# A change to a kernel

A Trainium2 kernel in Tile. Each change is traced through the code before it is run; then its result is given, and at the end why.

## The inputs

From the reference program:

~~~python
D_MODEL = 1024
BATCH = 1
SEQ = 256
DEPTH = 2
GRID_W = 64
CTX_LEN = 256
EPS = 1e-6
ROPE_THETA = 10000.0
Q_BLOCK = 128
FOURIER_WIDTH = D_MODEL // 4
FOURIER_GROUPS = 4
FOURIER_GROUP_DIM = FOURIER_WIDTH // FOURIER_GROUPS
DIFF_WIDTH = D_MODEL - FOURIER_WIDTH
DIFF_HEAD_DIM = 64
DIFF_V_DIM = 2 * DIFF_HEAD_DIM
DIFF_HEADS = DIFF_WIDTH // DIFF_V_DIM
IN_WIDTH_EVEN = 3 * DIFF_WIDTH + FOURIER_WIDTH
ATTN_SCALE = DIFF_HEAD_DIM ** -0.5
LAMBDA_STD = 0.1
CONV_WIDTH = 31
D_FF = -(-8 * D_MODEL // (3 * 256)) * 256
N_A_LAYERS = DEPTH // 2
N_B_LAYERS = DEPTH - N_A_LAYERS
D_RNN = D_MODEL
RG_HEADS = 4
RG_BLOCK = D_RNN // RG_HEADS
CONV_W = 4
RG_C = 8.0
HEAD_DIM = 128
N_HEADS = D_MODEL // HEAD_DIM
D_ATT = N_HEADS * HEAD_DIM
MOBA_BLOCK = 256
MOBA_TOPK = 3
Q_CHUNK = 16
NEG_INF = -1e30
_drawn_inputs = setup_inputs
def setup_inputs(seed=0):
    out = dict(first_inputs(seed))
    for name, value in second_inputs(seed + 1).items():
        if name != "x":
            out[name + "_2"] = value
    return out
def setup_inputs(seed=0):
    import zlib
    import numpy as np
    out = dict(_drawn_inputs(seed))
    spreads = {}
    factors = {'ev_lambda_q2': 8.0,
     'od_pw1_b': 8.0,
     'od_dw_b': 6.042,
     'od_ln_g': 3.55,
     'od_ln_b': 7.726,
     'od_pw2_b': 5.187,
     'norm_g_2': 5.685,
     'rg_conv_b_2': 7.574,
     'rg_b_a_2': 8.0,
     'rg_b_x_2': 8.0,
     'kv_norm_g_2': 8.0,
     'kv_mod_b_2': 8.0,
     'final_norm_g_2': 2.795}
    for name, (base, spread) in spreads.items():
        noise = np.random.default_rng([zlib.crc32(name.encode()), seed]).standard_normal(out[name].shape)
        drawn = base * np.exp(spread * noise) if base else spread * noise
        out[name] = jnp.asarray(drawn.astype(out[name].dtype))
    for name, factor in factors.items():
        out[name] = (out[name] * factor).astype(out[name].dtype)
    return out
~~~

## The kernel

This version passes the check below. Parts that the changes do not touch are left out, as marked.

~~~python
import math
from contextlib import ExitStack, contextmanager
import numpy as np
import concourse.bacc as bacc
import concourse.bass as bass
import concourse.tile as tile
from concourse import mybir
from concourse.bass_utils import run_bass_kernel_spmd
F32 = mybir.dt.float32
F32R = mybir.dt.float32r
AF = mybir.ActivationFunctionType
OP = mybir.AluOpType
AX = mybir.AxisListType
D = 1024
KT = 8
S = 256
FF = 2816
NF = FF // 256
EPS = 1e-6
HD = 6
TAPS = 31
HALO = TAPS // 2
# ... lines 23 to 37 left out
def _constants():
# ... lines 39 to 60 left out
    sc = np.zeros((128, 128), np.float32)
# ... lines 62 to 72 left out
    cb = np.concatenate([perm, cos, sin, ct, st, cc, sc, one_col], axis=1)
# ... lines 74 to 76 left out
NCB = 1984
# ... lines 78 to 84 left out
class Weights:
    RAW = 3
    def __init__(self, rawp, hlp, load, split):
        self.rawp, self.load_, self.split_ = rawp, load, split
        self.slots = [("h", hlp)] * 5
        self.chunks, self.raws, self.halves, self.held = [], {}, {}, []
        self.loaded = self.done = self.used = 0
    def add(self, kind, src):
        self.chunks.append((kind, src))
    def load(self, n=1):
        while n and self.loaded < min(len(self.chunks), self.done // 2 + self.RAW):
            raw = self.rawp.tile([128, 2048], F32, name="raw", tag="raw")
# ... lines 97 to 100 left out
    def ahead(self, n=9):
        while n and self.slots and self.done < 2 * self.loaded:
            c, j = divmod(self.done, 2)
            kind = self.chunks[c][0]
            raw = self.raws[c]
# ... lines 106 to 111 left out
            hi, lo = [slot[1].tile([128, a, 1024 // a], F32R, name=slot[0] + t, tag=slot[0] + t) for t in ("hi", "lo")]
# ... lines 113 to 119 left out
    def get(self, n=1):
        self.slots += self.held
        self.load(self.RAW)
        self.ahead()
        out = [self.halves.pop(self.used + i) for i in range(n)]
        self.held = [x[2] for x in out]
        self.used += n
        return [x[:2] for x in out]
def body(ctx, tc, A):
    nc = tc.nc
    V, ACT, G, SP, PE = nc.vector, nc.scalar, nc.gpsimd, nc.sync, nc.tensor
    ET = mybir.EngineType
    ctx.enter_context(tc.manual_schedule(engines={ET.PE, ET.SP}))
    consts = ctx.enter_context(tc.tile_pool(name="consts", bufs=1))
    rawp = ctx.enter_context(tc.tile_pool(name="rawp", bufs=3))
    hlp = ctx.enter_context(tc.tile_pool(name="hlp", bufs=5))
    mvp = ctx.enter_context(tc.tile_pool(name="mvp", bufs=3))
    wk = ctx.enter_context(tc.tile_pool(name="wk", bufs=2))
    psm = ctx.enter_context(tc.tile_pool(name="psm", bufs=3, space=bass.MemoryType.PSUM))
    psa = ctx.enter_context(tc.tile_pool(name="psa", bufs=4, space=bass.MemoryType.PSUM))
    psv = ctx.enter_context(tc.tile_pool(name="psv", bufs=1, space=bass.MemoryType.PSUM))
# ... lines 141 to 144 left out
    xT = consts.tile([128, KT, S], F32, name="xT")
# ... lines 146 to 149 left out
    def cview(name):
        o, n = COLS[name]
        return cols[:, o:o + n]
# ... lines 153 to 157 left out
    eps = consts.tile([128, 1], F32, name="eps")
# ... lines 159 to 161 left out
    def mm_tile():
        return psm.tile([128, 512], F32, name="mm", tag="mm")
    def acc_tile():
        return psa.tile([128, 512], F32, name="acc", tag="acc")
    def tmp(name="t", w=256, pool=None, bufs=2):
        return (pool or wk).tile([128, w], F32, name=name, tag=f"{name}{w}", bufs=bufs)
    sc = consts.tile([128, 24], F32, name="sc")
# ... lines 169 to 174 left out
    class mv:
# ... lines 176 to 178 left out
        tiles = {}
        acc = None
# ... lines 181 to 229 left out
    def mod(name):
        if SEG[name] not in mv.ready:
            flush()
        assert SEG[name] in mv.ready, name
        return mods[:, SEG[name]]
    def pump(n):
        for _ in range(n):
            w, s, q = mv_next("pe")
            if q == 0:
                flush()
                mv.ps = psv.tile([128, 256], F32, name="mvps", tag="mvps")
            o = 0 if s < 12 else 16
            for kk in range(2):
                k = 2 * q + kk
                st = st0[:, k] if s < 2 else sc[:, o + k:o + k + 1].to_broadcast([128, 32])
                for g in range(4):
                    PE.matmul(mv.ps[32 * g:32 * g + 32], st, w[:, kk, 256 * g:256 * g + 256],
                              start=(k == 0), stop=(k == KT - 1), skip_group_check=True, tile_position=(0, 32 * g))
            mv_done()
            if q == 3:
                ps = mv.ps
                mv.todo.append(lambda: mv_finish(s, ps))
    def dve_tick(n):
        for _ in range(n):
            if mv.used >= len(mv.chunks) or mv.chunks[mv.used][0] != "dve":
                return
            w, s, q = mv_next("dve")
            kk, half = divmod(mv.op, 2)
            k = 2 * q + kk
            o = 0 if s < 12 else 16
            c = sc[:, o + k:o + k + 1]
            cs = slice(512 * half, 512 * half + 512)
            if k == 0 and half == 0:
                flush()
                mv.acc = mv.accp()
            with later():
                if k == 0:
                    V.tensor_scalar(mv.acc[:, cs], w[:, kk, cs], c, None, op0=OP.mult)
                else:
                    V.scalar_tensor_tensor(out=mv.acc[:, cs], in0=w[:, kk, cs], scalar=c, in1=mv.acc[:, cs],
                                           op0=OP.mult, op1=OP.add)
            mv.op = (mv.op + 1) % 4
            if mv.op == 0:
                mv_done()
                if q == 3:
                    def sums(acc=mv.acc, s=s):
                        ps = psv.tile([128, 256], F32, name="mvps", tag="mvps")
                        for g in range(4):
                            PE.matmul(ps[32 * g:32 * g + 32], ones[:, 0:32], acc[:, 256 * g:256 * g + 256],
                                      start=True, stop=True, skip_group_check=True, tile_position=(0, 32 * g))
                        mv_finish(s, ps)
                    mv.todo += [lambda: None] * mv.lag + [sums]
    crit = []
    @contextmanager
    def later():
        with ExitStack() as st:
            for i in crit:
                st.enter_context(tc.issue_after(i))
            yield
    def gain(name, scale, g):
        t = consts.tile([128, KT], F32, name=name)
        V.scalar_tensor_tensor(out=t, in0=scale, scalar=1.0, in1=g, op0=OP.add, op1=OP.mult)
        return t
# ... lines 293 to 299 left out
    W = Weights(rawp, hlp, load, split)
# ... lines 301 to 306 left out
    def add_ffn(l):
        for f in range(NF + 1):
            if f < NF:
                W.add("cols", A[f"w13_{l}"][2 * f])
                W.add("cols", A[f"w13_{l}"][2 * f + 1])
            if f:
                W.add("down", A[f"w2_{l}"][f - 1])
    add_ffn(0)
    for name, n in (("pw1", 8), ("pw2", 4)):
        for c in range(n):
            W.add("cols", A[name][c])
    add_ffn(1)
    for c in range(4):
        W.add("cols", A["rg_w_in"][c])
    W.add("cols", A["rg_w_a"])
    W.add("cols", A["rg_w_x"])
    for c in range(4):
        W.add("cols", A["rg_w_in"][4 + c])
    for c in range(4):
        W.add("cols", A["rg_w_out"][c])
    for c in range(4):
        W.add("cols", A["w_k"][c])
    for c in range(4):
        W.add("cols", A["att_w_in"][c])
    for c in range(4):
        W.add("rows", A["w_v"][c])
        W.add("cols", A["att_w_in"][4 + c])
    for c in range(4):
# ... lines 335 to 341 stand in the diff
        PE.matmul(ps, hi[:, k], rl, start=False, stop=False, skip_group_check=True)
        PE.matmul(ps, lo[:, k], rh, start=False, stop=last, skip_group_check=True)
    def mm3(pss, whls, xhl, ks=range(KT), xs=None, bank=1, before=None):
        n = len(ks)
        for i, k in enumerate(ks):
            if before:
                before(k)
            for b, (ps, whl) in enumerate(zip(pss, whls)):
                mm3k(ps, whl, xhl, k, k, i == 0 and b % bank == 0, i == n - 1, xs)
    def hilo(hi, lo, t, bias=None):
        if bias is None:
            a = ACT.activation(hi, t, AF.Copy)
            b = V.tensor_tensor(out=lo, in0=t, in1=hi, op=OP.subtract)
        else:
# ... lines 356 to 363 stand in the diff
            crit.clear()
            pss = [(acc_tile() if n + i < (4 if before else 3) else mm_tile())[:, 0:256] for i in range(m)]
            mm3(pss, ws, hl, ks, before=before if n == 0 else None)
            for i in range(m):
                evac(n + i, pss[i])
                if hook:
                    hook(n + i)
            tick()
            n += m
    class Sums:
        def __init__(self, n=1, dve=0, weights=None, to=None):
            self.ps = mm_tile()
            self.n, self.pend, self.count, self.at, self.dve, self.acc = n, [], 0, 0, dve, None
            self.w, self.to = weights, to
        def add(self, *ts):
            if self.count < self.dve:
                if self.acc is None:
                    self.acc = ts
                else:
                    to = self.acc if self.to is None else self.to
                    for o, a, t in zip(to, self.acc, ts):
                        V.tensor_tensor(out=o, in0=a, in1=t, op=OP.add)
                    self.acc = to
                if self.count == self.dve - 1:
                    self.pend.append(self.acc)
            else:
                self.pend.append(ts)
            self.count += 1
        def square(self, x):
            sq = tmp("sa", bufs=2) if self.count == 0 and self.dve else tmp("sq", bufs=4)
            ACT.activation(sq, x, AF.Square)
            self.add(sq)
        def pe(self):
            last = KT - max(self.dve - 1, 0) - 1
            for ts in self.pend:
                for i, t in enumerate(ts):
                    for j in range(2):
                        o = self.ps[:, 2 * i + j:2 * i + j + 1] if self.w is None else self.ps[:, j:j + 3:2]
                        r = onesd[:, 0:1] if self.w is None else self.w[:, self.at]
                        PE.matmul(o, t[:, 128 * j:128 * j + 128], r,
# ... lines 404 to 415 stand in the diff
        return wk.tile([128, n], F32, name="sm", tag=f"sm{n}", bufs=4)
# ... lines 417 to 465 stand in the diff
                first = f == 0 and j == 0
                fin = last and j == 1
                gh, gl = ghl[0][:, j], ghl[1][:, j]
                PE.matmul(o, hi[:, n], gh, start=(first and n % 2 == 0), stop=False, skip_group_check=True)
                PE.matmul(o, hi[:, n], gl, start=False, stop=False, skip_group_check=True)
                PE.matmul(o, lo[:, n], gh, start=False, stop=fin, skip_group_check=True)
                if last and i % 4 == 3:
                    sums.pe()
# ... lines 474 to 479 stand in the diff
            gl = fp.tile([128, 2, 256], F32R, name="gl", tag="gl", bufs=2)
            def evac(j, ps):
                s = tmp("fs")
                ACT.activation(s, ps[:, 0:256], AF.Silu)
                g = tmp("fg")
# ... lines 485 to 496 stand in the diff
                crit.clear()
            else:
                for j in range(2):
                    ws = W.get(2)
                    ps = mm_tile()
                    mm3([ps[:, 0:256]], ws[0:1], hl)
                    mm3([ps[:, 256:512]], ws[1:2], hl)
                    evac(j, ps)
                    tick()
                    hook()
            if f == NF - 1:
                preload(AF.Sqrt)
            if prev is not None:
                down(*prev)
# ... lines 511 to 528 stand in the diff
            G.dma_start(fw[r:r + 64, g // 2, r:r + 64], A["fw"][g])
        G.memset(qz, 0.0)
        cT = vsb.rearrange("p a b -> p (a b)")[:, 0:2048].rearrange("p (k s) -> p k s", k=KT)
        xr = ksb[:, 2:6].rearrange("p a b -> p (a b)").rearrange("p (k s) -> p k s", k=KT)
        SP.dma_start(cT, A["cT"])
        mv_load()
        sx, sx2 = Sums(1, KT), Sums(1, KT)
        for k in range(KT):
            sx.square(xT[:, k])
        rx = rstd(sx)
        for k in range(KT):
            sx2.square(cT[:, k])
        pump(1)
        rc = rstd(sx2, 1)
        pump(1)
        with ExitStack() as p0:
            cxp = p0.enter_context(tc.tile_pool(name="cxp", bufs=1))
            hh = cxp.tile([128, KT, 512], F32R, name="h0hi")
            hl_ = cxp.tile([128, KT, 512], F32R, name="h0lo")
            pump(1)
            flush()
            gx = gain("gx", mod("a0.sc1"), cview("mix_g0"))
            gc = gain("gc", modc[:, 1], cview("mix_g0"))
            for k in range(KT):
                V.scalar_tensor_tensor(out=cT[:, k], in0=cT[:, k], scalar=gc[:, k:k + 1], in1=rc,
                                       op0=OP.mult, op1=OP.mult)
                V.scalar_tensor_tensor(out=xr[:, k], in0=xT[:, k], scalar=gx[:, k:k + 1], in1=rx,
# ... lines 556 to 564 left out
            lam = l0.tile([128, 1], F32, name="lam")
            V.scalar_tensor_tensor(out=lam, in0=le[:, 0:1], scalar=0.2, in1=le[:, 1:2], op0=OP.add, op1=OP.subtract)
# ... lines 567 to 573 left out
            lmb = cview("rg_lambda")
            ACT.activation(e, lmb, AF.Abs)
            ACT.activation(e, e, AF.Exp, scale=-1.0)
            V.tensor_scalar(z, e, 2.0, None, op0=OP.add)
            V.reciprocal(z, z)
# ... lines 579 to 584 left out
            V.tensor_tensor(out=pz, in0=pz, in1=z, op=OP.mult)
            V.tensor_scalar(sp4, lmb, -4.0, 0.0, op0=OP.mult, op1=OP.max)
            V.scalar_tensor_tensor(out=sp4, in0=pz, scalar=8.0, in1=sp4, op0=OP.mult, op1=OP.add)
            V.tensor_scalar(nsp4, sp4, -1.0, None, op0=OP.mult)
            V.tensor_scalar(sp2, sp4, 0.5, None, op0=OP.mult)
            hb = consts.tile([128, 2, 8], F32, name="hb")
# ... lines 591 to 597 stand in the diff
            for k in range(KT):
                if k == 1:
                    W.ahead(2)
                hilo(hh[:, k, 0:256], hl_[:, k, 0:256], cT[:, k], modc[:, 0, k:k + 1])
                crit[:] = hilo(hh[:, k, 256:512], hl_[:, k, 256:512], xr[:, k], shx[:, k:k + 1])
            vacc = cxp.tile([128, 1024], F32, name="vacc")
            mv.accp = lambda: vacc
            def rope(src, outs):
                pr = mm_tile()[:, 0:256]
                PE.matmul(pr, cbv("perm"), src, start=True, stop=True)
                t1 = tmp("rp1", pool=cxp)
                V.tensor_tensor(out=t1, in0=src, in1=cbv("cos"), op=OP.mult)
                t2 = tmp("rp2", pool=cxp, bufs=1)
# ... lines 611 to 617 left out
            pk = [mm_tile(), mm_tile()]
            mm3(pk, W.get(2), (hh, hl_))
            crit.clear()
            for h in range(HD):
# ... lines 622 to 633 left out
            for h in range(HD):
                ps = mm_tile()[:, 0:256]
                mm3([ps], W.get(1), (hh, hl_), xs=slice(256, 512))
                ropes()
                kr = tmp("kr", pool=cxp)
                ACT.activation(kr, ps, AF.Copy)
                pend.append((kr, [(0, 64, qz[0:64, h, 0]), (64, 128, qz[64:128, h, 1])]))
                tick()
                dve_tick(2)
            def rows(ws, tb, hh, hl_):
                ps = mm_tile()[:, 0:256]
                ts = slice(128 * tb, 128 * tb + 128)
                for k in range(KT):
                    hi, lo = ws[k // 4]
                    PE.matmul(ps, hh[:, k, ts], hi[:, k % 4], start=(k == 0), stop=False)
                    PE.matmul(ps, hh[:, k, ts], lo[:, k % 4], start=False, stop=False)
                    PE.matmul(ps, hl_[:, k, ts], hi[:, k % 4], start=False, stop=(k == KT - 1))
                return ps
            for c in range(4):
                ws = W.get(2)
                for tb in (range(4) if c < 3 else range(2, 4)):
                    ps = rows(ws, tb, hh, hl_)
                    ropes()
                    if c < 3:
                        ACT.activation(vsb[:, tb, 256 * c:256 * c + 256], ps, AF.Copy)
                    else:
                        ACT.activation(fsb[:, tb - 2], ps, AF.Copy)
                    tick()
                    dve_tick(2)
# ... lines 663 to 670 stand in the diff
            pss = psv.tile([128, 256], F32, name="mvps", tag="mvps")[0:32]
            sg = at.tile([128, 1], F32, name="sg", tag="sg", bufs=1)
            V.tensor_scalar(sg, col("subln_g"), 0.8, None, op0=OP.mult)
            half = {}
            aTs = {}
            def scores(i):
# ... lines 677 to 679 left out
                for c in range(2):
                    sp_ = acc_tile()
                    PE.matmul(sp_, qz[:, h, c, 128 * qb:128 * qb + 128], ksb[:, h], start=True, stop=True)
                    V.tensor_reduce(out=s[:, c:c + 1], in_=sp_, axis=AX.X, op=OP.max)
                    V.tensor_scalar(s[:, 2 + c:3 + c], s[:, c:c + 1], -0.125, None, op0=OP.mult)
                    ACT.activation(p[:, c], sp_, AF.Exp, bias=s[:, 2 + c:3 + c], scale=0.125,
                                   accum_out=s[:, 4 + c:5 + c])
                half[i] = (p, s)
            def combine(i):
                p, s = half[i]
                V.reciprocal(s[:, 6:8], s[:, 4:6])
                V.tensor_scalar(s[:, 7:8], s[:, 7:8], lam, None, op0=OP.mult)
                V.tensor_scalar(p[:, 1], p[:, 1], s[:, 7:8], None, op0=OP.mult)
                V.scalar_tensor_tensor(out=p[:, 0], in0=p[:, 0], scalar=s[:, 6:7], in1=p[:, 1],
                                       op0=OP.mult, op1=OP.subtract)
            def turn(i):
                h, qb = divmod(i, 2)
                p, _ = half.pop(i)
# ... lines 698 to 731 left out
            def channels(cbk):
# ... lines 733 to 736 left out
                ACT.activation(zs, pz, AF.Copy)
                pzs.append(zs)
            def groups(cbk):
                pf = mm_tile()[:, 0:256]
                PE.matmul(pf, fw[:, cbk], pzs[cbk], start=True, stop=True)
                t = tmp("fg")
                ACT.activation(t, pf, AF.Copy)
                hilo(oh[:, HD + cbk], ol[:, HD + cbk], t)
            def subln(h):
                pb = mm_tile()[:, 0:256]
                PE.matmul(pb, ident[0:32, h:h + 1].to_broadcast([32, 128]), rr[0:32], start=True, stop=True)
                t = tmp("ht")
                V.scalar_tensor_tensor(out=t, in0=osb[:, h], scalar=sg, in1=pb, op0=OP.mult, op1=OP.mult)
                hilo(oh[:, h], ol[:, h], t)
            NH = 2 * HD
            for i in range(NH + 2):
# ... lines 753 to 758 left out
                if i >= 2:
                    turn(i - 2)
                if i >= 4 and i % 2 == 0:
                    values((i - 4) // 2)
                if i >= 5 and i % 2 == 1:
# ... lines 764 to 769 stand in the diff
            channels(1)
            groups(0)
            groups(1)
            rt = at.tile([128, 256], F32, name="rt", tag="rt", bufs=1)
# ... lines 774 to 808 stand in the diff
        PADW = 288
        XW = S + 28
        up = cv.tile([128, 3, PADW], F32, name="up")
        G.memset(up, 0.0)
        vv = cv.tile([128, KT, S], F32, name="vv")
# ... lines 814 to 824 stand in the diff
            x4s[n] = x4
        def taps(n):
            w4 = cv.tile([128, 4, 8, 32], F32, name="w4", tag="w4", bufs=2)
            with later():
                V.tensor_tensor(out=w4, in0=quad[:, None, None, :].to_broadcast([128, 4, 8, 32]),
                                in1=dww[:, n, :, :, None].to_broadcast([128, 4, 8, 32]), op=OP.mult)
# ... lines 831 to 834 left out
        sums = Sums(2, KT - 1, to=(macc, sq0))
        def center(n):
            V.tensor_tensor(out=vv[:, n], in0=vv[:, n], in1=s4, op=OP.subtract)
            sq = tmp("sq", bufs=4)
            ACT.activation(sq, vv[:, n], AF.Square)
            sums.add(vv[:, n], sq)
        def conv(n):
            x4, w4 = x4s.pop(n), w4s.pop(n)
            pc = acc_tile()[:, 0:256]
            for r in range(8):
                for g in range(4):
                    PE.matmul(pc[32 * g:32 * g + 32], w4[:, g, r], x4[:, g, 4 * r:4 * r + S],
                              start=(r == 0), stop=(r == 7), skip_group_check=True, tile_position=(0, 32 * g))
            ACT.activation(vv[:, n], pc, AF.Identity, bias=col("dw_b", n))
            if n == 1:
                V.tensor_tensor(out=macc, in0=vv[:, 0], in1=vv[:, 1], op=OP.add)
            elif n in (2, 3):
                V.tensor_tensor(out=macc, in0=macc, in1=vv[:, n], op=OP.add)
            elif n > 3:
                center(n)
        def shift():
# ... lines 856 to 866 stand in the diff
        for n in range(2, KT):
            ws = W.get(2)
            p = mm_tile()
            mm3([p[:, 0:256]], ws[0:1], hl)
            mm3([p[:, 256:512]], ws[1:2], hl)
            glu(n, p[:, 0:256], p[:, 256:512])
            taps(n - 1)
            tick()
            dve_tick(3)
# ... lines 876 to 881 left out
        gate = mod("a1.g1")
        gb = cv.tile([128, KT], F32, name="gb")
        V.tensor_tensor(out=gb, in0=gate, in1=cview("pw2_b"), op=OP.mult)
# ... lines 885 to 887 left out
        sums.pe()
        preload(AF.Sqrt)
        conv(KT - 1)
        pump(1)
        sums.pe()
        pump(1)
        mu = sums.ps[:, 0:2]
        rn = small(4)
        var = small()
        m2 = small()
        V.tensor_copy(m2, mu)
        V.tensor_tensor(out=var, in0=m2, in1=m2, op=OP.mult)
        V.tensor_tensor(out=var, in0=sums.ps[:, 2:4], in1=var, op=OP.subtract)
        ACT.activation(var, var, AF.Sqrt, bias=eps)
        V.reciprocal(rn[:, 0:2], var)
# ... lines 903 to 909 stand in the diff
            V.tensor_tensor(out=t, in0=t, in1=rnb[:, 256:512], op=OP.add)
            t2 = tmp("fs")
            ACT.activation(t2, t, AF.Silu, bias=col("ln_b", n), scale=col("ln_g", n))
            hilo(sh[:, n], sl[:, n], t2)
# ... lines 914 to 920 stand in the diff
        fg2 = consts.tile([128, KT, 2], F32, name="fg2")
# ... lines 922 to 967 stand in the diff
        crit[:] = last
        def gates(n):
            hd, j = divmod(n, 2)
            ps = mm_tile()
            mm3([ps[:, 0:256]], [wax[j]], (uh, ul), (2 * hd, 2 * hd + 1))
            mm3([ps[:, 256:512]], [wax[2 + j]], (uh, ul), (2 * hd, 2 * hd + 1))
            th = tmp("fs")
            ACT.activation(th, ps[:, 0:256], AF.Tanh, bias=hb[:, 0, n:n + 1], scale=0.5)
            th2 = tmp("fg")
            ACT.activation(th2, ps[:, 256:512], AF.Tanh, bias=hb[:, 1, n:n + 1], scale=0.5)
            V.tensor_scalar(av[:, n], th, 1.0, sp4[:, n:n + 1], op0=OP.add, op1=OP.mult)
            V.scalar_tensor_tensor(out=bv[:, n], in0=th2, scalar=1.0, in1=cu[:, n], op0=OP.add, op1=OP.mult)
        def decay(n0, n1):
            for t, f, c in ((a2, AF.Exp, -2.0), (tv, AF.Tanh, 1.0), (av, AF.Exp, -1.0)):
                ACT.activation(t[:, n0:n1], av[:, n0:n1], f, scale=c)
# ... lines 983 to 986 left out
            gates(n)
            if n in (3, 5, 7):
                decay({3: 0, 5: 4, 7: 6}[n], n + 1)
        for n in range(KT):
            with later():
# ... lines 992 to 998 stand in the diff
            V.tensor_tensor_scan(hs, av[:, n], bv[:, n], 0.0, OP.mult, OP.add)
            sg = tmp("fg")
            ACT.activation(sg, ps, AF.Silu)
# ... lines 1002 to 1025 stand in the diff
        sm = 128.0 ** -0.5
        probs, pTs, sgs = {}, {}, {}
        def scores2(h):
            s = ab.tile([128, 8], F32, name="s2", tag="s2", bufs=6)
            ps = []
            for qb in range(2):
                w = 128 * (qb + 1)
                sp_ = acc_tile()[:, 0:w]
                PE.matmul(sp_, qq[:, h, 128 * qb:128 * qb + 128], kk[:, h, 0:w], start=True, stop=True)
# ... lines 1035 to 1040 left out
                ACT.activation(p, p, AF.Exp, bias=s[:, 4 * qb + 1:4 * qb + 2], scale=sm,
# ... lines 1042 to 1044 left out
        def norm2(h):
            ps, s = probs[h]
            for qb in range(2):
                V.reciprocal(s[:, 4 * qb + 3:4 * qb + 4], s[:, 4 * qb + 2:4 * qb + 3])
                V.tensor_scalar(ps[qb], ps[qb], s[:, 4 * qb + 3:4 * qb + 4], None, op0=OP.mult)
        def turn2(h):
# ... lines 1051 to 1057 left out
            ACT.activation(pT[:, 0], pt[:, 0:256], AF.Copy)
            ACT.activation(pT[:, 1, 128:256], pt[:, 384:512], AF.Copy)
            pTs[h] = pT
        def values2(h):
            pT = pTs.pop(h)
            po = mm_tile()[:, 0:256]
# ... lines 1064 to 1066 left out
            t = tmp("ht")
            V.tensor_tensor(out=t, in0=sgs.pop(h), in1=po, op=OP.mult)
            hilo(oh[:, h], ol[:, h], t)
        def gate2(h):
            ps = mm_tile()[:, 0:256]
            mm3([ps], W.get(1), ha)
            sg = tmp("fg")
            ACT.activation(sg, ps, AF.Silu)
            sgs[h] = sg
        scores2(0)
        scores2(1)
        norm2(0)
# ... lines 1079 to 1085 stand in the diff
            gate2(2 * c)
            if c < 3:
                scores2(2 * c + 2)
            turn2(2 * c + 1)
            values2(2 * c)
            if c < 3:
# ... lines 1092 to 1097 left out
        sums = residual_project((oh, ol), mod("m1.g"))
        rb = rstd(sums)
        for k in range(KT):
            V.scalar_tensor_tensor(out=xT[:, k], in0=xT[:, k], scalar=col("final_norm_g_2", k), in1=rb,
                                   op0=OP.mult, op1=OP.mult)
            if k in (3, 5, 7):
                k0 = {3: 0, 5: 4, 7: 6}[k]
                SP.dma_start(A["out"][k0:k + 1].rearrange("k p s -> p k s"), xT[:, k0:k + 1])
# ... lines 1106 to 1161 left out
def kernel(**inputs):
    arrays = _layout_inputs(inputs)
    nc = bacc.Bacc("TRN2", target_bir_lowering=False, num_devices=1)
    A = {k: nc.dram_tensor(f"{k}_d", v.shape, mybir.dt.from_np(v.dtype), kind="ExternalInput").ap()
         for k, v in arrays.items()}
    A["out"] = nc.dram_tensor("out_d", (KT, 128, S), F32, kind="ExternalOutput").ap()
# ... lines 1168 to 1172 left out
~~~

## The check

Each version is built for the chip and then run in the instruction-level simulator with its race detector on. The run must end, and the outputs must be finite and agree with the reference within bounds. A version can fail by a data race, a semaphore race, a deadlock, NaN or inf, wrong values, a read of memory that it has not written, or a refusal by the build. The simulator fills memory that was never written with NaN and refuses most reads of bytes that still belong to an earlier tile. Tile gives a tile its slot at its first write; tiles of one tag take their slots in the order in which the code first writes them, while other ready work may be reordered; a deadlock over slots is found when the kernel is built.

## Change 1, to the kernel above

~~~diff
--- before.py
+++ after.py
@@ -335,7 +335,7 @@
         W.add("cols", A["att_w_out"][c])
     def mm3k(ps, whl, xhl, k, kx, first, last, xs=None):
         hi, lo = whl
-        xh, xl = xhl
+        xh, xl = xhl[:2]
         rh = xh[:, kx] if xs is None else xh[:, kx, xs]
         rl = xl[:, kx] if xs is None else xl[:, kx, xs]
         PE.matmul(ps, hi[:, k], rh, start=first, stop=False, skip_group_check=True)
@@ -356,8 +356,7 @@
             a = ACT.activation(hi, t, AF.Identity, bias=bias)
             b = V.scalar_tensor_tensor(out=lo, in0=t, scalar=bias, in1=hi, op0=OP.add, op1=OP.subtract)
         return [a.ins, b.ins]
-    def project(nblocks, hl, evac, first=2, hook=None, ks=range(KT), before=None):
-        n = 0
+    def project(nblocks, hl, evac, first=2, hook=None, ks=range(KT), before=None, n=0):
         while n < nblocks:
             m = first if n == 0 else 1
             ws = W.get(m)
@@ -404,12 +403,12 @@
                                   start=(self.at == 0 and i + j == 0), stop=(self.at == last), skip_group_check=True)
                 self.at += 1
             self.pend = []
-    def spread(v):
+    def spread(v, room=acc_tile):
         n = v.shape[1]
         dg = wk.tile([128, 4, 128], F32, name="dg", tag="dg", bufs=1)[:, 0:n]
         for j in range(n):
             V.tensor_scalar(dg[:, j], ident, v[:, j:j + 1], None, op0=OP.mult)
-        ps = acc_tile()[:, 0:128 * n]
+        ps = room()[:, 0:128 * n]
         PE.matmul(ps, ones, dg.rearrange("p a b -> p (a b)"), start=True, stop=True)
         return ps
     def small(n=2):
@@ -417,49 +416,96 @@
     dum = consts.tile([128, 1], F32, name="dum")
     def preload(func):
         ACT.activation(dum, eps, func)
+    def inverse(sums):
+        r = small()
+        ACT.activation(r, sums.ps[:, 0:2], AF.Sqrt, bias=eps)
+        V.reciprocal(r, r)
+        return r
     def rstd(sums, fillers=0):
         sums.pe()
         pump(fillers)
-        r = small()
-        ACT.activation(r, sums.ps[:, 0:2], AF.Sqrt, bias=eps)
-        V.reciprocal(r, r)
-        return spread(r)
-    def htile(pool, bufs=2):
-        hh = pool.tile([128, KT, S], F32R, name="hhi", tag="hhi", bufs=bufs)
-        hl = pool.tile([128, KT, S], F32R, name="hlo", tag="hlo", bufs=bufs)
-        return hh, hl
+        return spread(inverse(sums))
+    hn = []
+    def htile():
+        pool = hn[0]
+        hn.reverse()
+        hh = pool.tile([128, KT, S + 2], F32R, name="hhi", tag="hhi")
+        hl = pool.tile([128, KT, S + 2], F32R, name="hlo", tag="hlo")
+        return hh[:, :, 0:S], hl[:, :, 0:S], hh, hl
     def modulated(x, rb, gn, sh, hl, ks=range(KT)):
-        hi, lo = hl
+        hi, lo = hl[:2]
         for k in ks:
             t = tmp("ht")
             V.scalar_tensor_tensor(out=t, in0=x[:, k], scalar=gn[:, k:k + 1], in1=rb, op0=OP.mult, op1=OP.mult)
             last = hilo(hi[:, k], lo[:, k], t, bias=sh[:, k:k + 1])
         return last
+    class Raw:
+        def __init__(self, g, sh, hl=None):
+            self.g, self.sh = g, sh
+            self.hl = hl or htile()[2:]
+            hi, lo = self.hl
+            v = sh[:, :, None].to_broadcast([128, KT, 2])
+            ACT.activation(hi[:, :, S:], v, AF.Copy)
+            V.tensor_tensor(out=lo[:, :, S:], in0=v, in1=hi[:, :, S:], op=OP.subtract)
+        def add(self, n):
+            hi, lo = self.hl
+            g = self.g[:, n:n + 1]
+            ACT.activation(hi[:, n, 0:S], xT[:, n], AF.Identity, scale=g)
+            V.scalar_tensor_tensor(out=lo[:, n, 0:S], in0=xT[:, n], scalar=g, in1=hi[:, n, 0:S],
+                                   op0=OP.mult, op1=OP.subtract)
+        def products(self, sums, chain=inverse):
+            ws = W.get(4)
+            crit.clear()
+            pss = [acc_tile()[:, 0:S + 2] for _ in range(4)]
+            def before(k):
+                if k == 2:
+                    sums.pe()
+                    self.r = chain(sums)
+                if k == 4:
+                    self.rb = spread(self.r, mm_tile)
+            mm3(pss, ws, self.hl, before=before)
+            return pss
+        def normed(self):
+            h = htile()
+            crit[:] = modulated(xT, self.rb, self.g, self.sh, h)
+            self.rs = tmp("sa", bufs=2)
+            with later():
+                ACT.activation(self.rs, self.rb, AF.Copy)
+            return h
+        def settle(self, ps):
+            t, b = tmp("sq", bufs=4), small(1)
+            V.tensor_copy(b, ps[:, S:S + 1])
+            V.tensor_tensor(out=t, in0=ps[:, 0:S], in1=self.rs, op=OP.mult)
+            return t, b
     def residual(ps, n, gate):
         V.scalar_tensor_tensor(out=xT[:, n], in0=ps, scalar=gate[:, n:n + 1], in1=xT[:, n],
                                op0=OP.mult, op1=OP.add)
-    def residual_project(hl, gate, first=4, hook=None, ks=range(KT), before=None):
+    def residual_project(hl, gate, raw=None, ks=range(KT), before=None):
         sums = Sums(1, KT)
         def evac(n, ps):
             residual(ps, n, gate)
             sums.square(xT[:, n])
-            if hook:
-                hook(n)
+            if raw:
+                raw.add(n)
         preload(AF.Sqrt)
-        project(KT, hl, evac, first, None, ks, before)
+        project(KT, hl, evac, 4, None, ks, before)
         return sums
-    def ffn(fp, hl, gate, cols2, hook, late):
-        acc = [acc_tile().rearrange("p (a b) -> p a b", a=2) for _ in range(4)]
-        sums = None
+    def ffn(fp, raw, pss, gate, cols2, hook, following):
+        hl = raw.normed()
+        acc = []
+        sums = nxt = None
         def down(f, ghl):
-            nonlocal sums
+            nonlocal sums, nxt
             w2 = W.get(2)
             last = f == NF - 1
             order = [(j, n) for j in range(2) for n in range(KT)]
             if last:
                 g = mod(gate)
+                nxt = following()
                 sums = Sums(1, 6) if cols2 is None else Sums(1, 0, cols2)
                 order = [(j, n) for m in range(4) for n in (2 * m, 2 * m + 1) for j in range(2)]
+            if not acc:
+                acc.extend(acc_tile().rearrange("p (a b) -> p a b", a=2) for _ in range(4))
             for i, (j, n) in enumerate(order):
                 hi, lo = w2[j]
                 o = acc[n // 2][:, n % 2]
@@ -474,6 +520,7 @@
                     for n in (i // 2 - 1, i // 2):
                         residual(acc[n // 2][:, n % 2], n, g)
                         sums.square(xT[:, n])
+                        nxt.add(n)
         prev = None
         for f in range(NF):
             gh = fp.tile([128, 2, 256], F32R, name="gh", tag="gh", bufs=2)
@@ -485,12 +532,15 @@
                 V.tensor_tensor(out=g, in0=s, in1=ps[:, 256:512], op=OP.mult)
                 hilo(gh[:, j], gl[:, j], g)
             if f == 0:
-                ws = W.get(4)
-                ps = [mm_tile(), mm_tile()]
-                mm3([ps[0][:, 0:256], ps[0][:, 256:512], ps[1][:, 0:256], ps[1][:, 256:512]], ws, hl, bank=2)
-                evac(0, ps[0])
-                evac(1, ps[1])
-                pump(late)
+                for j in range(2):
+                    t, b = raw.settle(pss[2 * j])
+                    s = tmp("fs")
+                    ACT.activation(s, t, AF.Silu, bias=b)
+                    t, b = raw.settle(pss[2 * j + 1])
+                    g = tmp("fg")
+                    V.scalar_tensor_tensor(out=g, in0=t, scalar=b, in1=s, op0=OP.add, op1=OP.mult)
+                    hilo(gh[:, j], gl[:, j], g)
+                pump(4)
                 tick()
                 hook()
                 hook()
@@ -511,18 +561,18 @@
                 hook()
             prev = (f, (gh, gl))
         down(*prev)
-        return sums
+        return nxt, sums
     with ExitStack() as p1:
         l0 = p1.enter_context(tc.tile_pool(name="l0", bufs=1))
-        cb = l0.tile([128, NCB], F32, name="cb")
+        ksb = l0.tile([128, HD * 512], F32, name="ksb", tag="ksb").rearrange("p (a b) -> p a b", a=HD)
+        qz = l0.tile([128, HD * 512], F32, name="qz", tag="qz").rearrange("p (a c b) -> p a c b", a=HD, c=2)
+        fsb = l0.tile([128, 2, 256], F32, name="fsb")
+        fw = l0.tile([128, 2, 128], F32, name="fw")
+        vsb = l0.tile([128, 3072], F32, name="vsb", tag="vsb").rearrange("p (a b) -> p a b", a=4)
+        cb = l0.tile([128, KT * (S + 2)], F32, name="cb", tag="cb")
         def cbv(name):
             o, n = CB_OFF[name]
             return cb[:, o:o + n]
-        ksb = l0.tile([128, HD, 512], F32, name="ksb")
-        qz = l0.tile([128, HD, 2, 256], F32, name="qz")
-        vsb = l0.tile([128, 4, 768], F32, name="vsb")
-        fsb = l0.tile([128, 2, 256], F32, name="fsb")
-        fw = l0.tile([128, 2, 128], F32, name="fw")
         G.memset(fw, 0.0)
         for g in range(4):
             r = 64 * (g % 2)
@@ -591,7 +641,7 @@
             V.tensor_scalar(hb[:, 0], cview("rg_b_a"), 0.5, None, op0=OP.mult)
             V.tensor_scalar(hb[:, 1], cview("rg_b_x"), 0.5, None, op0=OP.mult)
             W.load(1)
-            SP.dma_start(cb, A["cb"])
+            SP.dma_start(cb[:, 0:NCB], A["cb"])
             pump(2)
             flush()
             shx = mod("a0.sh1")
@@ -663,8 +713,6 @@
             while mv.chunks[mv.used][0] == "dve":
                 dve_tick(1)
             flush()
-        att = p1.enter_context(tc.tile_pool(name="att", bufs=2))
-        oh, ol = htile(att, 1)
         with ExitStack() as p2:
             at = p2.enter_context(tc.tile_pool(name="at", bufs=2))
             osb = at.tile([128, HD, 256], F32, name="osb", tag="osb", bufs=1)
@@ -764,6 +812,9 @@
                     squares((i - 5) // 2)
             values(HD - 1)
             preload(AF.Sqrt)
+            oh = l0.tile([128, HD * 512], F32R, name="oh", tag="ksb")[:, 0:KT * S]
+            ol = l0.tile([128, HD * 512], F32R, name="ol", tag="qz")[:, 0:KT * S]
+            oh, ol = [t.rearrange("p (k s) -> p k s", s=S) for t in (oh, ol)]
             times(1)
             channels(0)
             squares(HD - 1)
@@ -774,35 +825,26 @@
             ACT.activation(rt[0:32], pss, AF.Sqrt, bias=eps[0:32], scale=1.0 / 128)
             rr = at.tile([128, 256], F32, name="rr", tag="rr", bufs=1)
             V.reciprocal(rr[0:32], rt[0:32])
-            sums = residual_project((oh, ol), mod("a0.g1"), 4, None, (6, 7, 0, 1, 2, 3, 4, 5),
+            rh = l0.tile([128, 3072], F32R, name="rh", tag="vsb")[:, 0:KT * (S + 2)]
+            rl = l0.tile([128, KT * (S + 2)], F32R, name="rl", tag="cb")
+            raw = Raw(gain("gf0", mod("a0.sc2"), cview("ffn_g0")), mod("a0.sh2"),
+                      [t.rearrange("p (k s) -> p k s", k=KT) for t in (rh, rl)])
+            sums = residual_project((oh, ol), mod("a0.g1"), raw, (6, 7, 0, 1, 2, 3, 4, 5),
                                     lambda k: subln((k + 2) % KT) if k not in (4, 5) else None)
-    hn = ctx.enter_context(tc.tile_pool(name="hn", bufs=2))
+            pss = raw.products(sums)
+    hn += [ctx.enter_context(tc.tile_pool(name=f"hn{i}", bufs=1)) for i in range(2)]
     mvx = ctx.enter_context(tc.tile_pool(name="mvx", bufs=1))
     mv.free.append(("mvx", mvx))
     W.slots.append(("x", mvx))
     mv_load()
-    def ffn_layer(fp, l, sums, sh, scale, gate, name, cols2, hook):
-        g = gain(name, mod(scale), cview(f"ffn_g{l}"))
-        sh = mod(sh)
-        pump(1)
-        rb = rstd(sums, 1)
-        hl = htile(hn)
-        pump(1 if l == 0 else 2)
-        crit[:] = modulated(xT, rb, g, sh, hl)
-        return ffn(fp, hl, gate, cols2, hook, 1 if l == 0 else 0)
     with tc.tile_pool(name="f0", bufs=1) as fp:
         mv.accp = lambda: fp.tile([128, 1024], F32, name="vacc", tag="vacc")
-        sums = ffn_layer(fp, 0, sums, "a0.sh2", "a0.sc2", "a0.g2", "gf0", None, lambda: dve_tick(2))
+        raw, sums = ffn(fp, raw, pss, "a0.g2", None, lambda: dve_tick(2),
+                        lambda: Raw(gain("g1", mod("a1.sc1"), cview("mix_g1")), mod("a1.sh1")))
         while mv.chunks[mv.used][0] == "dve":
             dve_tick(1)
-    g1 = gain("g1", mod("a1.sc1"), cview("mix_g1"))
-    sh1 = mod("a1.sh1")
-    pump(1)
-    rb = rstd(sums, 1)
-    hl = htile(hn)
-    pump(1)
-    pump(1)
-    crit[:] = modulated(xT, rb, g1, sh1, hl)
+    pss = raw.products(sums)
+    hl = raw.normed()
     with ExitStack() as p3:
         cv = p3.enter_context(tc.tile_pool(name="cv", bufs=1))
         mv.accp = lambda: cv.tile([128, 1024], F32, name="vacc", tag="vacc")
@@ -814,11 +856,13 @@
         pw1b = cview("pw1_b")
         dww = cview("dw_w").rearrange("p (n g r) -> p n g r", n=KT, g=4)
         x4s, w4s = {}, {}
-        def glu(n, pa, pg):
+        def glu(n, pa, pg, ba=None, bg=None):
+            ba = pw1b[:, n:n + 1] if ba is None else ba
+            bg = pw1b[:, 8 + n:9 + n] if bg is None else bg
             sg = tmp("fs")
-            ACT.activation(sg, pg, AF.Sigmoid, bias=pw1b[:, 8 + n:9 + n])
-            V.scalar_tensor_tensor(out=up[:, n % 3, HALO:HALO + S], in0=pa, scalar=pw1b[:, n:n + 1],
-                                   in1=sg, op0=OP.add, op1=OP.mult)
+            ACT.activation(sg, pg, AF.Sigmoid, bias=bg)
+            V.scalar_tensor_tensor(out=up[:, n % 3, HALO:HALO + S], in0=pa, scalar=ba, in1=sg,
+                                   op0=OP.add, op1=OP.mult)
             x4 = cv.tile([128, 4, XW], F32, name="x4", tag="x4", bufs=3)
             for t in range(4):
                 SP.dma_start(x4[32 * t:32 * t + 32], up[:, n % 3, t:t + XW])
@@ -856,11 +900,12 @@
             pm = mm_tile()[:, 0:256]
             PE.matmul(pm, onesd, macc, start=True, stop=True)
             ACT.activation(s4, pm, AF.Copy, scale=2.0)
-        ws = W.get(4)
-        ps = [mm_tile(), mm_tile()]
-        mm3([ps[0][:, 0:256], ps[0][:, 256:512], ps[1][:, 0:256], ps[1][:, 256:512]], ws, hl, bank=2)
-        glu(0, ps[0][:, 0:256], ps[0][:, 256:512])
-        glu(1, ps[1][:, 0:256], ps[1][:, 256:512])
+        for n in range(2):
+            (ta, ba), (tg, bg) = [raw.settle(p) for p in pss[2 * n:2 * n + 2]]
+            V.tensor_tensor(out=ba, in0=ba, in1=pw1b[:, n:n + 1], op=OP.add)
+            V.tensor_tensor(out=bg, in0=bg, in1=pw1b[:, 8 + n:9 + n], op=OP.add)
+            glu(n, ta, tg, ba, bg)
+        pump(4)
         taps(0)
         tick()
         crit.clear()
@@ -903,7 +948,7 @@
         V.scalar_tensor_tensor(out=rn[:, 2:4], in0=m2, scalar=-1.0, in1=rn[:, 0:2], op0=OP.mult, op1=OP.mult)
         rnb = spread(rn)
         pump(1)
-        sh, sl = htile(hn)
+        sh, sl, _, _ = htile()
         for n in range(KT):
             t = tmp("ht")
             V.tensor_tensor(out=t, in0=vv[:, n], in1=rnb[:, 0:256], op=OP.mult)
@@ -914,7 +959,8 @@
         pump(1)
         for n in range(KT):
             V.tensor_scalar(xT[:, n], xT[:, n], gb[:, n:n + 1], None, op0=OP.add)
-        sums = residual_project((sh, sl), gate)
+        raw = Raw(gain("gf1", mod("a1.sc2"), cview("ffn_g1")), mod("a1.sh2"))
+        sums = residual_project((sh, sl), gate, raw)
     with tc.tile_pool(name="f1", bufs=1) as fp:
         mv.accp = lambda: fp.tile([128, 1024], F32, name="vacc", tag="vacc")
         fg = cview("final_g")
@@ -922,46 +968,53 @@
         V.memset(fg2, 1.0 / D)
         V.tensor_tensor(out=fg2[:, :, 1], in0=fg2[:, :, 1], in1=fg, op=OP.mult)
         V.tensor_tensor(out=fg2[:, :, 1], in0=fg2[:, :, 1], in1=fg, op=OP.mult)
-        sums = ffn_layer(fp, 1, sums, "a1.sh2", "a1.sc2", "a1.g2", "gf1", fg2, lambda: dve_tick(2))
+        def following():
+            g2 = gain("g2", mod("m0.sc"), cview("norm_g20"))
+            V.tensor_tensor(out=g2, in0=g2, in1=fg, op=OP.mult)
+            return Raw(g2, mod("m0.sh"))
+        pss = raw.products(sums)
+        raw, sums = ffn(fp, raw, pss, "a1.g2", fg2, lambda: dve_tick(2), following)
         while mv.chunks[mv.used][0] == "dve":
             dve_tick(1)
-    g2 = gain("g2", mod("m0.sc"), cview("norm_g20"))
-    V.tensor_tensor(out=g2, in0=g2, in1=fg, op=OP.mult)
-    sh2 = mod("m0.sh")
-    pump(1)
-    sums.pe()
-    r1c, rbc = small(), small()
-    V.tensor_scalar(rbc, sums.ps[:, 0:2], EPS, EPS * EPS, op0=OP.mult, op1=OP.add)
-    V.tensor_tensor(out=rbc, in0=rbc, in1=sums.ps[:, 2:4], op=OP.add)
-    ACT.activation(rbc, rbc, AF.Sqrt)
-    V.reciprocal(rbc, rbc)
-    pump(1)
-    rb = spread(rbc)
-    pump(1)
+    r1c = small()
+    def chain(sums):
+        r = small()
+        V.tensor_scalar(r, sums.ps[:, 0:2], EPS, EPS * EPS, op0=OP.mult, op1=OP.add)
+        V.tensor_tensor(out=r, in0=r, in1=sums.ps[:, 2:4], op=OP.add)
+        ACT.activation(r, r, AF.Sqrt)
+        V.reciprocal(r, r)
+        ACT.activation(r1c, sums.ps[:, 0:2], AF.Sqrt, bias=eps)
+        V.reciprocal(r1c, r1c)
+        return r
+    pss = raw.products(sums, chain)
+    hl = raw.normed()
     with ExitStack() as p4:
         rg = p4.enter_context(tc.tile_pool(name="rg", bufs=1))
-        hl = htile(hn)
-        crit[:] = modulated(xT, rb, g2, sh2, hl)
-        pump(1)
-        ACT.activation(r1c, sums.ps[:, 0:2], AF.Sqrt, bias=eps)
-        V.reciprocal(r1c, r1c)
         ub = rg.tile([128, KT, S + 3], F32, name="ub")
         G.memset(ub[:, :, 0:3], 0.0)
         cu = rg.tile([128, KT, S], F32, name="cu")
         av = rg.tile([128, KT, S], F32, name="av")
         a2 = rg.tile([128, KT, S], F32, name="a2")
         tv = ub.rearrange("p k s -> p (k s)")[:, 0:KT * S].rearrange("p (k s) -> p k s", k=KT)
-        uh, ul = htile(hn)
+        uh, ul, _, _ = htile()
         cw = cview("rg_conv_w").rearrange("p (k t) -> p k t", k=KT)
         last = []
         def evac_u(n, ps):
-            ACT.activation(ub[:, n, 3:3 + S], ps, AF.Copy)
+            if n < 4:
+                t, b = raw.settle(ps)
+                ACT.activation(ub[:, n, 3:3 + S], t, AF.Identity, bias=b)
+                ps = ub[:, n, 3:3 + S]
+            else:
+                ACT.activation(ub[:, n, 3:3 + S], ps, AF.Copy)
             ACT.activation(cu[:, n], ps, AF.Identity, scale=cw[:, n, 3:4], bias=col("rg_conv_b", n))
             for t in range(3):
                 V.scalar_tensor_tensor(out=cu[:, n], in0=ub[:, n, t:t + S], scalar=cw[:, n, t:t + 1],
                                        in1=cu[:, n], op0=OP.mult, op1=OP.add)
             last[:] = hilo(uh[:, n], ul[:, n], cu[:, n])
-        project(KT, hl, evac_u, 4)
+        for n in range(4):
+            evac_u(n, pss[n])
+        pump(4)
+        project(KT, hl, evac_u, 1, n=4)
         r1 = spread(r1c)
         wax = W.get(4)
         bv = cu
@@ -992,7 +1045,7 @@
                 V.scalar_tensor_tensor(out=xT[:, n], in0=xT[:, n], scalar=fg[:, n:n + 1], in1=r1,
                                        op0=OP.mult, op1=OP.mult)
         ACT.activation(tv, tv, AF.Sqrt, scale=0.25)
-        yh, yl = htile(hn)
+        yh, yl, _, _ = htile()
         def evac_g(n, ps):
             V.tensor_tensor(out=bv[:, n], in0=tv[:, n], in1=bv[:, n], op=OP.mult)
             hs = tmp("fs")
@@ -1002,24 +1055,24 @@
             V.tensor_tensor(out=hs, in0=hs, in1=sg, op=OP.mult)
             hilo(yh[:, n], yl[:, n], hs)
         project(KT, hl, evac_g, first=1)
-        sums = residual_project((yh, yl), mod("m0.g"))
-    gk = gain("gk", mod("kv.sc"), cview("kv_norm_g"))
+        raw = Raw(gain("gk", mod("kv.sc"), cview("kv_norm_g")), mod("kv.sh"))
+        sums = residual_project((yh, yl), mod("m0.g"), raw)
     ga = gain("ga", mod("m1.sc"), cview("norm_g21"))
-    shk, sha = mod("kv.sh"), mod("m1.sh")
-    pump(1)
-    rb = rstd(sums, 1)
-    pump(1)
+    sha = mod("m1.sh")
+    pss = raw.products(sums)
+    hk = raw.normed()
     with ExitStack() as p5:
         ab = p5.enter_context(tc.tile_pool(name="ab", bufs=2))
-        hk = htile(hn)
-        ha = htile(hn)
-        crit[:] = modulated(xT, rb, gk, shk, hk)
-        pump(1)
+        ha = htile()
+        pump(4)
         assert mv.used == len(mv.chunks)
         kk, vb, qq = [mvp.tile([128, 2, 1024], F32, name="mvp", tag="mvp") for _ in range(3)]
         kk, qq = [t.rearrange("p a (k s) -> p (a k) s", s=S) for t in (kk, qq)]
-        project(KT, hk, lambda n, ps: ACT.activation(kk[:, n], ps, AF.Copy), 4,
-                lambda n: modulated(xT, rb, ga, sha, ha, [n]))
+        for n in range(4):
+            t, b = raw.settle(pss[n])
+            ACT.activation(kk[:, n], t, AF.Identity, bias=b)
+        modulated(xT, raw.rs, ga, sha, ha)
+        project(KT, hk, lambda n, ps: ACT.activation(kk[:, n], ps, AF.Copy), 1, n=4)
         project(KT, ha, lambda n, ps: ACT.activation(qq[:, n], ps, AF.Copy), 1)
         oh = ab.tile([128, KT, S], F32R, name="oh", bufs=1)
         ol = ab.tile([128, KT, S], F32R, name="ol", bufs=1)
@@ -1079,7 +1132,7 @@
         for c in range(4):
             ws = W.get(2)
             for tb in range(2):
-                ps = rows(ws, tb, *hk)
+                ps = rows(ws, tb, *hk[:2])
                 ACT.activation(vb[:, tb, 256 * c:256 * c + 256], ps, AF.Copy)
             norm2(2 * c + 1)
             turn2(2 * c)
~~~

### Trace

1. The hunks in order.
- `mm3k`: takes `xhl[:2]`, because `htile` now returns four views.
- `project`: `n` becomes a parameter.
- `spread`: gains `room`, default `acc_tile`.
- `inverse`, `hn`, `htile`: one pool with `bufs=2` becomes two pools with one slot per tag, used alternately through `hn.reverse()`.
- `Raw`: 258-wide hi/lo pair, four `acc` tiles, one `mm` tile for `rb`, tags `sa256`, `sq256`, `sm1`.
- `residual_project`, `ffn`: `raw.add(n)`, late `acc`, `following()`.
- `l0`: tags `ksb`, `qz`, `vsb`, `cb`, later reused by `oh`, `ol`, `rh`, `rl`; `cb` widened.
- `att` removed; pools `hn0`, `hn1` added; `ffn_layer` removed.
- `glu`: per-call biases; first two blocks come from `settle`.
- p4: `uh`, `yh` from `htile()`; `evac_u` takes four settled blocks; `project(..., 1, n=4)`.
- p5: `hk = raw.normed()`, `ha = htile()`, the first four `kk` blocks settled.

2. Is the 258-column product legal? `[128, 258]` fp32 is 1032 bytes, within one 2 KiB bank, and each of four `acc` tiles has its own bank. `mm3` has `bank=1`, so each sets `start` at k=0. Columns 256 and 257 hold `sh`, written by `Raw.__init__` on ScalarE (hi) and VectorE (lo), before the matmuls that read them. This closes.

3. Does `spread(self.r, mm_tile)` find room while four `acc` tiles are open? `psm` has three slots: `sums.ps`, `rb`, one more. `sums.pe()` at k=2 and `spread` at k=4 sit in PE order, and neither needs a value from the open accumulations. No cycle here.

4. Are the four `acc` tiles released before `ffn` needs its own four? At f=0, `settle` reads `pss[0..3]`. `acc.extend` comes inside `down`, first called at f=1 after the settles. The settle reads depend on `rs` only, written from `rb`. Closed: the first writes of `ffn`'s own four are the matmuls in `down`.

5. Layer 0 aliases: `rh` has 8*258 = 2064 columns inside the 3072 of tag `vsb`; `rl` has 2064, equal to the new `cb`; the DMA writes `cb[:, 0:NCB]`, 1984 columns, and `cbv` offsets stay within that. `oh` takes 8*256 = 2048 of the 3072 of `ksb`. First writes wait for the old tiles' last accesses: `ksb` and `qz` end with the scores, `vsb` with `values`. Nothing printed reads them after `oh` is written.

6. `hn` space: each tile is 8*258*4 = 8256 bytes, four tiles 33024, against 4*8192 = 32768 before. Growth is 256 bytes, and `att` left. Small.

7. Which pool does each `htile()` call get? `hn[0]` is taken and then the list is reversed, so calls alternate strictly. The layer-0 `Raw` passes `hl`, a non-empty list, so `hl or htile()[2:]` makes no call. After `hn += [...]`:
 - call 1, `ffn` layer 0 `normed`: hn0
 - call 2, `following` Raw g1: hn1
 - call 3, `hl = raw.normed()` for conv: hn0
 - call 4, `sh, sl`: hn1
 - call 5, Raw gf1: hn0
 - call 6, `ffn` layer 1 `normed`: hn1
 - call 7, Raw g2: hn0
 - call 8, `hl = raw.normed()` before p4: hn1
 - call 9, `uh, ul`: hn0
 - call 10, `yh, yl`: hn1
 - call 11, Raw gk: hn0
 - call 12, `hk`: hn1
 - call 13, `ha`: hn0

8. Is each earlier holder finished at reuse? Call 2 takes hn1 fresh. Call 3 takes hn0: layer 0's `hl` last feeds the f=10 gate products, all before. Call 4 takes hn1: Raw g1's pair was last read by `products`. Call 5 takes hn0: conv's `hl` is last read in the n=2..7 loop. Call 6 takes hn1 after `residual_project((sh, sl), ...)`. Call 7 takes hn0 after `products`. Call 8 takes hn1 after the layer-1 FFN. Call 9 takes hn0 after Raw g2's products. All close.

9. Call 10: is call 8's `hl` finished? No. After `yh, yl, _, _ = htile()` stands `project(KT, hl, evac_g, first=1)`, with that same `hl` as moving operand for n=0..7. `evac_g(0)` ends with `hilo(yh[:, n], yl[:, n], hs)`, the first write of `yh`. The tag `hhi` in hn1 has one slot, held by `hl` until its last reader, the n=7 matmuls. So `evac_g(0)`'s write waits for the n=7 matmuls. In the older single pool with `bufs=2`, `uh`'s slot, free after the gates, could serve `yh`; here `uh` sits in hn0 and cannot help.

10. Can PE run all eight blocks without that write? `project` with no `before` gives n=0,1,2 `acc` tiles and n=3..7 `mm` tiles, of which there are three. So n=6 needs n=3 evacuated and n=7 needs n=4. `evac_g` uses `hs = tmp("fs")` and `sg = tmp("fg")`, two slots each. `hs(0)` and `hs(1)` are held by their `hilo`, which cannot finish without `yh`. `hs(2)` gets no slot, so the multiply of n=2, which frees `sg(2)`, does not run. `sg(0)` and `sg(1)` free after their multiplies, so `sg(2)` and `sg(3)` fit, and n=3's PSUM can free; `sg(4)` cannot get a slot. `ps(4)` therefore stays held, n=7 has no `mm` tile, and `hl` is never released. The cycle is closed: `yh` write → release of `hl` → matmuls n=7 → `sg(4)` → `hs(2)` → `hilo(0)` → `yh`. Weight supply only tightens it.

11. Could an unseen line change the parity? `hn` is a list only in the new code, and every changed line is printed; lines left out predate it. The count in step 7 stands.

12. Remaining places: Raw gk (call 11) takes hn0 after `uh`, last read in the gates, `hk` (call 12) takes hn1 after `yh`, `ha` takes hn0 after Raw gk's `products`; all three close. In `glu`, `ba` and `bg` are `sm1` tiles written by `tensor_copy` before the add. `following()` moves `mod("a1.sc1")` inside the last `down`; whether the segment is ready depends on the left-out chunk order, so no finding rests on it.

13. Ranking: the slot cycle of steps 9 and 10 is independent of timing, since it follows from the slot counts of these tags, the data dependencies and the order of first writes within each tag, and the scheduler should meet it while building. No race or wrong value was found ahead of it. The forecast is a deadlock over the `hhi`/`hlo` slot of hn1 at `yh`.

Verdict before the run: it deadlocks (chance of passing: 7 in 100).

### Result

The version deadlocked.

~~~text
DeadlockException: Deadlock detected!
Tile hhi_9026 (needed by I-9079, InstActivation from kernel.py::353) is waiting for a slot of tag 'hhi' (without tag= or offset=, a tile's tag is its name) of pool 'hn1' (bufs=1); all of that tag's slots are held by hhi_8531.
Tile fs_9150 (needed by I-9151, InstTensorScalarPtr from kernel.py::1052) is waiting for a slot of tag 'fs256' of pool 'wk' (bufs=2); all of that tag's slots are held by fs_9074, fs_9111.
Tile fg_9228 (needed by I-9229, InstActivation from kernel.py::1054) is waiting for a slot of tag 'fg256' of pool 'wk' (bufs=2); all of that tag's slots are held by fg_9152, fg_9189.
Tile mm_9313 (needed by I-9314, InstMatmult from kernel.py::341) is waiting for a slot of tag 'mm' (without tag= or offset=, a tile's tag is its name) of pool 'psm' (bufs=3); all of that tag's slots are held by mm_9200, mm_9237, mm_9276.
Tile hhi_9354 (needed by I-9356, InstActivation from kernel.py::298) is waiting for a slot of tag 'hhi' (without tag= or offset=, a tile's tag is its name) of pool 'hlp' (bufs=5); all of that tag's slots are held by hhi_9118, hhi_9157, hhi_9194, hhi_9233, hhi_9309.
Tile raw_9358 (needed by I-9359, InstDMACopy from kernel.py::294) is waiting for a slot of tag 'raw' (without tag= or offset=, a tile's tag is its name) of pool 'rawp' (bufs=3); all of that tag's slots are held by raw_9122, raw_9198, raw_9274.
Tile xhi_9497 (needed by I-9499, InstActivation from kernel.py::298) is waiting for a slot of tag 'xhi' (without tag= or offset=, a tile's tag is its name) of pool 'mvx' (bufs=1); all of that tag's slots are held by xhi_9270.
If the tiles on a line above must be live at the same time, raise bufs= for their tag or give some of them another tag.
  line 1221, in kernel: with tile.TileContext(nc) as tc, ExitStack() as ctx:
~~~

## Trying a fix

Steps 9 and 10 found this fault. hhi_9026 is `yh`, hhi_8531 is the pair `hl` of call 8, in hn1 with bufs=1; fs_9150, fg_9228 and mm_9313 are the stalled `hs(2)`, `sg(4)` and block 7. `yh` needs hn0, free of `uh` after the gates.

~~~diff
--- before.py
+++ after.py
@@ -1046,4 +1046,5 @@
                                        op0=OP.mult, op1=OP.mult)
         ACT.activation(tv, tv, AF.Sqrt, scale=0.25)
+        hn.reverse()
         yh, yl, _, _ = htile()
         def evac_g(n, ps):
~~~

The added reversal gives `yh` hn0, whose `uh` ends with the gates, already issued. Every later call flips too: Raw gk takes hn1 after `project(KT, hl, evac_g, first=1)`, `hk` takes hn0 after the products with `yh`, and `ha` takes hn1 after Raw gk's products. No space is added. The risk is a second fault hidden behind the deadlock, in p5 or in the numbers, since nothing has yet been simulated. Chance of passing: 84 in 100.

The patched version passed the check.

The run confirms that with `yh` in hn0 the build orders, and that the outputs agree; it was not run on a chip. The patch cures the fault: it changes which slot `yh` takes and switches off no check. It keeps both one-slot pools and all of `Raw`. It gives up one overlap: Raw gk's first writes now wait for the last read of `hl`. Calls 1 to 9 show no other place to mend.

## Why change 1 failed

The rule is Tile's: a tile takes its slot at its first write, and with one slot per tag it waits there for the earlier holder's last access, here a read. Here `hn.reverse()` gives every second `htile()` call the same pool. Before the change, one pool with `bufs=2` let `yh` take the slot of `uh`, free after the gates, while `hl` kept the other.

On a chip. The build stops while the instructions are being ordered, so no program exists and nothing reaches a chip.

The trace in hindsight. The forecast of a deadlock was right. Steps 7, 9 and 10 decided it and hold: hn1 gets calls 2, 4, 6, 8, 10 and 12, so `hl` and `yh` meet there, and three `mm` slots serve n=3 to 7. Step 12 left open whether `mod("a1.sc1")` is ready; the build got as far as ordering, so the assert in `mod` did not fire. Step 5 touches left-out attention lines, and the patched version, which passed, bears its order out.

To carry over. When a pool with two slots becomes two one-slot pools taken in turn, number every allocation through the whole kernel. For each one, check that the earlier holder of that slot can reach its last read without the new tile's first write. A last read that stands later in the code is harmless if it can still run while that write waits; it deadlocks where, as here, the work that leads to it needs slots that only the waiting write can free. The place to look first is a loop that reads the old tile and writes the new one.
